# Staging the first half of the third output-projection chunk in separate buffers, with its PSUM free-count wait relaxed

A Trainium2 kernel in raw Bass, reviewed for correctness before it was run.

## The reference

~~~python
import math
import jax, jax.numpy as jnp
from jax import lax
import numpy as np
D_MODEL = 1024
BATCH = 1
SEQ = 256
DEPTH = 2
DEC_BATCH = 1
DEC_SEQ = 512
PAST_LEN = 128
N_MEM = 256
HY_WIDTH = 512
HY_CONV = 3
HY_EMB = 33
HY_BANDS = (HY_EMB - 1) // 2
HY_ORDER = 64
HY_DECAY_TARGET = 1e-2
HY_FAST_PCT = 0.3
HY_SLOW_PCT = 1.5
SSM_WIDTH = 512
SSM_HEAD_DIM = 64
SSM_HEADS = SSM_WIDTH // SSM_HEAD_DIM
SSM_GROUPS = 2
SSM_STATE = 128
SSM_CONV = 5
SSM_CHUNK = 128
BC_WIDTH = SSM_GROUPS * SSM_STATE
XBC_WIDTH = SSM_WIDTH + 2 * BC_WIDTH
MIX_WIDTH = HY_WIDTH + SSM_WIDTH
IN_WIDTH = 3 * HY_WIDTH + SSM_WIDTH + XBC_WIDTH + 2 * SSM_HEADS
XA_HEADS = 4
XA_HEAD_DIM = D_MODEL // XA_HEADS
D_FF = 4 * D_MODEL
EPS = 1e-5
kernel_name = "hyena_ssd_parallel_encoder"
f32 = jnp.float32
def rmsnorm(x, w):
    xf = x.astype(f32)
    y = xf * lax.rsqrt(jnp.mean(xf * xf, axis=-1, keepdims=True) + EPS) * w.astype(f32)
    return y.astype(x.dtype)
def centred_dwconv(x, w, b):
    K = w.shape[0]
    pad = K // 2
    L = x.shape[1]
    xp = jnp.pad(x, ((0, 0), (pad, pad), (0, 0)))
    return sum(xp[:, k:k + L] * w[k] for k in range(K)) + b
def hyena_filters(L, fw1, fb1, fw2, fb2, fw3, fb3, freq):
    t = jnp.linspace(0.0, 1.0, L, dtype=f32)[:, None]
    w = (2.0 * math.pi / L) * jnp.arange(L, dtype=f32)[:, None]
    f = jnp.linspace(1e-4, HY_BANDS - 1, HY_BANDS, dtype=f32)[None, :]
    feats = jnp.concatenate([t, jnp.cos(f * w), -jnp.sin(f * w)], axis=-1)
    fr = freq.astype(f32)
    h = jnp.sin(fr * (feats @ fw1.astype(f32) + fb1.astype(f32)))
    h = jnp.sin(fr * (h @ fw2.astype(f32) + fb2.astype(f32)))
    h = (h @ fw3.astype(f32) + fb3.astype(f32)).reshape(L, 2, HY_WIDTH)
    max_decay = math.log(HY_DECAY_TARGET) / HY_FAST_PCT
    min_decay = math.log(HY_DECAY_TARGET) / HY_SLOW_PCT
    deltas = jnp.abs(jnp.linspace(min_decay, max_decay, HY_WIDTH, dtype=f32))
    h = h * jnp.exp(-t * deltas)[:, None, :]
    return h[:, 0], h[:, 1]
def bidir_long_conv(u, h_fwd, h_bwd):
    L = u.shape[1]
    k = jnp.concatenate([h_fwd, jnp.zeros((1, h_fwd.shape[1]), f32), h_bwd[:0:-1]], axis=0)
    kf = jnp.fft.rfft(k, n=2 * L, axis=0)
    uf = jnp.fft.rfft(u.astype(f32), n=2 * L, axis=1)
    return jnp.fft.irfft(uf * kf[None], n=2 * L, axis=1)[:, :L]
def segsum_exp(a):
    q = a.shape[-1]
    cs = jnp.cumsum(a, axis=-1)
    diff = cs[..., :, None] - cs[..., None, :]
    mask = jnp.tril(jnp.ones((q, q), dtype=bool))
    return jnp.where(mask, jnp.exp(jnp.where(mask, diff, 0.0)), 0.0)
def ssd_scan(x, dt, A, B, C):
    b, l, h, p = x.shape
    g, n = B.shape[2], B.shape[3]
    r = h // g
    q = SSM_CHUNK
    c = l // q
    xd = (x.astype(f32) * dt[..., None]).reshape(b, c, q, g, r, p)
    dA = (dt * A.astype(f32)).reshape(b, c, q, g, r).transpose(0, 3, 4, 1, 2)
    Bc = B.astype(f32).reshape(b, c, q, g, n)
    Cc = C.astype(f32).reshape(b, c, q, g, n)
    a_cs = jnp.cumsum(dA, axis=-1)
    Lmat = segsum_exp(dA)
    cb = jnp.einsum("bclgn,bcsgn->bgcls", Cc, Bc)
    y_diag = jnp.einsum("bgrcls,bcsgrp->bclgrp", cb[:, :, None] * Lmat, xd)
    decay_states = jnp.exp(a_cs[..., -1:] - a_cs)
    states = jnp.einsum("bcsgn,bgrcs,bcsgrp->bcgrpn", Bc, decay_states, xd)
    chunk_decay = jnp.exp(a_cs[..., -1])
    def step(hstate, inp):
        s, d = inp
        return hstate * d[..., None, None] + s, hstate
    h0 = jnp.zeros((b, g, r, p, n), f32)
    _, prev = lax.scan(step, h0, (jnp.moveaxis(states, 1, 0), jnp.moveaxis(chunk_decay, -1, 0)))
    prev = jnp.moveaxis(prev, 0, 1)
    y_off = jnp.einsum("bclgn,bcgrpn,bgrcl->bclgrp", Cc, prev, jnp.exp(a_cs))
    return (y_diag + y_off).reshape(b, l, h, p)
def hybrid_mixer(u, p, i):
    b, L, _ = u.shape
    proj = u @ p["w_in"][i]
    o1 = 3 * HY_WIDTH
    o2 = o1 + SSM_WIDTH
    o3 = o2 + XBC_WIDTH
    hy = centred_dwconv(proj[..., :o1], p["hy_conv_w"][i], p["hy_conv_b"][i])
    x0, x1, v = jnp.split(hy, 3, axis=-1)
    h_fwd, h_bwd = hyena_filters(L, p["hy_fw1"][i], p["hy_fb1"][i], p["hy_fw2"][i], p["hy_fb2"][i],
                                 p["hy_fw3"][i], p["hy_fb3"][i], p["hy_sin_freq"][i])
    z = (v * x1).astype(f32)
    z = bidir_long_conv(z, h_fwd, h_bwd) + z * p["hy_bias"][i].astype(f32)
    y_hy = rmsnorm(x0.astype(f32) * z, p["hy_norm"][i])
    gate = proj[..., o1:o2]
    xbc = jax.nn.silu(centred_dwconv(proj[..., o2:o3], p["ssm_conv_w"][i], p["ssm_conv_b"][i]))
    xs = xbc[..., :SSM_WIDTH].reshape(b, L, SSM_HEADS, SSM_HEAD_DIM)
    Bm = xbc[..., SSM_WIDTH:SSM_WIDTH + BC_WIDTH].reshape(b, L, SSM_GROUPS, SSM_STATE)
    Cm = xbc[..., SSM_WIDTH + BC_WIDTH:].reshape(b, L, SSM_GROUPS, SSM_STATE)
    dt = jax.nn.softplus(proj[..., o3:].astype(f32).reshape(b, L, 2, SSM_HEADS)
                         + p["ssm_dt_bias"][i].astype(f32))
    A = -jnp.exp(p["ssm_A_log"][i].astype(f32))
    y_f = ssd_scan(xs, dt[:, :, 0], A[0], Bm, Cm)
    y_b = ssd_scan(xs[:, ::-1], dt[:, ::-1, 1], A[1], Bm[:, ::-1], Cm[:, ::-1])[:, ::-1]
    y_ssm = y_f + y_b + xs.astype(f32) * p["ssm_D"][i].astype(f32)[:, None]
    y_ssm = rmsnorm(y_ssm.reshape(b, L, SSM_WIDTH) * jax.nn.silu(gate.astype(f32)), p["ssm_norm"][i])
    y = jnp.concatenate([y_hy, y_ssm], axis=-1).astype(u.dtype)
    return y @ p["w_out"][i]
def memory_cross_attention(u, mem_n, w_q, w_kv, w_o):
    b, L, _ = u.shape
    m = mem_n.shape[1]
    q = (u @ w_q).reshape(b, L, XA_HEADS, XA_HEAD_DIM)
    kv = (mem_n @ w_kv).reshape(b, m, 2, XA_HEADS, XA_HEAD_DIM)
    k, v = kv[:, :, 0], kv[:, :, 1]
    s = jnp.einsum("bqhd,bkhd->bhqk", q.astype(f32), k.astype(f32)) * (XA_HEAD_DIM ** -0.5)
    a = jax.nn.softmax(s, axis=-1)
    o = jnp.einsum("bhqk,bkhd->bqhd", a, v.astype(f32)).reshape(b, L, D_MODEL).astype(u.dtype)
    return o @ w_o
def trunk(x, mem, p):
    for i in range(DEPTH):
        x = x + hybrid_mixer(rmsnorm(x, p["norm_mix"][i]), p, i).astype(x.dtype)
        x = x + memory_cross_attention(rmsnorm(x, p["norm_xattn"][i]), rmsnorm(mem, p["norm_mem"][i]),
                                       p["w_q"][i], p["w_kv"][i], p["w_o"][i]).astype(x.dtype)
        hdn = rmsnorm(x, p["norm_mlp"][i]) @ p["w_up"][i]
        x = x + (jnp.square(jax.nn.relu(hdn)) @ p["w_down"][i]).astype(x.dtype)
    return rmsnorm(x, p["norm_final"])
def setup_inputs(seed: int = 0) -> dict:
    key = jax.random.key(seed)
    ks = iter(jax.random.split(key, 40))
    def nrm(shape, scale):
        return scale * jax.random.normal(next(ks), shape, f32)
    def gain(shape):
        return 1.0 + nrm(shape, 0.02)
    dt0 = jnp.exp(jax.random.uniform(next(ks), (DEPTH, 2, SSM_HEADS), f32, math.log(1e-3), math.log(1e-1)))
    dt_bias = dt0 + jnp.log(-jnp.expm1(-dt0))
    a_log = jnp.log(jax.random.uniform(next(ks), (DEPTH, 2, SSM_HEADS), f32, 1.0, 16.0))
    return {
        "x_prompt": nrm((BATCH, SEQ, D_MODEL), 1.0),
        "x_sample": nrm((DEC_BATCH, DEC_SEQ, D_MODEL), 1.0),
        "mem_prompt": nrm((BATCH, N_MEM, D_MODEL), 1.0),
        "mem_sample": nrm((DEC_BATCH, N_MEM, D_MODEL), 1.0),
        "norm_mix": gain((DEPTH, D_MODEL)),
        "w_in": nrm((DEPTH, D_MODEL, IN_WIDTH), D_MODEL ** -0.5),
        "hy_conv_w": nrm((DEPTH, HY_CONV, 3 * HY_WIDTH), HY_CONV ** -0.5),
        "hy_conv_b": nrm((DEPTH, 3 * HY_WIDTH), 0.02),
        "hy_fw1": nrm((DEPTH, HY_EMB, HY_ORDER), HY_EMB ** -0.5),
        "hy_fb1": nrm((DEPTH, HY_ORDER), 0.02),
        "hy_fw2": nrm((DEPTH, HY_ORDER, HY_ORDER), HY_ORDER ** -0.5),
        "hy_fb2": nrm((DEPTH, HY_ORDER), 0.02),
        "hy_fw3": nrm((DEPTH, HY_ORDER, 2 * HY_WIDTH), HY_ORDER ** -0.5),
        "hy_fb3": nrm((DEPTH, 2 * HY_WIDTH), 0.02),
        "hy_sin_freq": gain((DEPTH, HY_ORDER)),
        "hy_bias": nrm((DEPTH, HY_WIDTH), 0.1),
        "hy_norm": gain((DEPTH, HY_WIDTH)),
        "ssm_conv_w": nrm((DEPTH, SSM_CONV, XBC_WIDTH), SSM_CONV ** -0.5),
        "ssm_conv_b": nrm((DEPTH, XBC_WIDTH), 0.02),
        "ssm_dt_bias": dt_bias,
        "ssm_A_log": a_log,
        "ssm_D": gain((DEPTH, SSM_HEADS)),
        "ssm_norm": gain((DEPTH, SSM_WIDTH)),
        "w_out": nrm((DEPTH, MIX_WIDTH, D_MODEL), MIX_WIDTH ** -0.5),
        "norm_xattn": gain((DEPTH, D_MODEL)),
        "norm_mem": gain((DEPTH, D_MODEL)),
        "w_q": nrm((DEPTH, D_MODEL, D_MODEL), D_MODEL ** -0.5),
        "w_kv": nrm((DEPTH, D_MODEL, 2 * D_MODEL), D_MODEL ** -0.5),
        "w_o": nrm((DEPTH, D_MODEL, D_MODEL), D_MODEL ** -0.5),
        "norm_mlp": gain((DEPTH, D_MODEL)),
        "w_up": nrm((DEPTH, D_MODEL, D_FF), D_MODEL ** -0.5),
        "w_down": nrm((DEPTH, D_FF, D_MODEL), D_FF ** -0.5),
        "norm_final": gain((D_MODEL,)),
    }
def reference(x_prompt, x_sample, mem_prompt, mem_sample, norm_mix, w_in, hy_conv_w, hy_conv_b,
              hy_fw1, hy_fb1, hy_fw2, hy_fb2, hy_fw3, hy_fb3, hy_sin_freq, hy_bias, hy_norm,
              ssm_conv_w, ssm_conv_b, ssm_dt_bias, ssm_A_log, ssm_D, ssm_norm, w_out,
              norm_xattn, norm_mem, w_q, w_kv, w_o, norm_mlp, w_up, w_down, norm_final):
    p = dict(norm_mix=norm_mix, w_in=w_in, hy_conv_w=hy_conv_w, hy_conv_b=hy_conv_b,
             hy_fw1=hy_fw1, hy_fb1=hy_fb1, hy_fw2=hy_fw2, hy_fb2=hy_fb2, hy_fw3=hy_fw3, hy_fb3=hy_fb3,
             hy_sin_freq=hy_sin_freq, hy_bias=hy_bias, hy_norm=hy_norm,
             ssm_conv_w=ssm_conv_w, ssm_conv_b=ssm_conv_b, ssm_dt_bias=ssm_dt_bias, ssm_A_log=ssm_A_log,
             ssm_D=ssm_D, ssm_norm=ssm_norm, w_out=w_out,
             norm_xattn=norm_xattn, norm_mem=norm_mem, w_q=w_q, w_kv=w_kv, w_o=w_o,
             norm_mlp=norm_mlp, w_up=w_up, w_down=w_down, norm_final=norm_final)
    y_prompt = trunk(x_prompt, mem_prompt, p)
    y_sample = trunk(x_sample, mem_sample, p)
    return (y_prompt, y_sample)
_drawn_inputs = setup_inputs
def setup_inputs(seed=0):
    import zlib
    import numpy as np
    out = dict(_drawn_inputs(seed))
    spreads = {}
    factors = {'hy_sin_freq': 3.323,
     'hy_norm': 3.898,
     'ssm_D': 8.0,
     'ssm_norm': 3.972,
     'norm_xattn': 8.0,
     'norm_mem': 8.0,
     'norm_mlp': 2.688,
     'norm_final': 2.743}
    for name, (base, spread) in spreads.items():
        noise = np.random.default_rng([zlib.crc32(name.encode()), seed]).standard_normal(out[name].shape)
        drawn = base * np.exp(spread * noise) if base else spread * noise
        out[name] = __import__('jax').numpy.asarray(drawn.astype(out[name].dtype))
    for name, factor in factors.items():
        out[name] = (out[name] * factor).astype(out[name].dtype)
    return out
~~~

## The kernel before

This version deadlocked:

~~~text
DeadlockException: Deadlock detected!
simulate(): machine quiescent with 14 timeline(s) still parked — deadlock:
  core 0 I-14306: parked on SemWait { wait: SyncWait { sync_type: semaphore, id: 136, ant_name: Some("stat_bc"), wait_mode: sem_ge_reg, wait_value: None, wait_reg: Some("DVE_tmp_14298") }, receive_overhead_ns: 7 }
  core 0 I-14307: parked on DeviceAcquire { device: Engine { engine: DVE, component: WAIT_STAGE }, role: OTHER, parts: DeviceParts { mask: 65535, mode: 0 } }
  core 0 I-14309: parked on DeviceAcquire { device: Engine { engine: DVE, component: WAIT_STAGE }, role: OTHER, parts: DeviceParts { mask: 65535, mode: 0 } }
  core 0 I-14310: parked on DeviceAcquire { device: Engine { engine: DVE, component: WAIT_STAGE }, role: OTHER, parts: DeviceParts { mask: 65535, mode: 0 } }
  core 0 I-14312: parked on DeviceAcquire { device: Engine { engine: DVE, component: WAIT_STAGE }, role: OTHER, parts: DeviceParts { mask: 65535, mode: 0 } }
  core 0 I-14313: parked on DeviceAcquire { device: Engine { engine: DVE, component: WAIT_STAGE }, role: OTHER, parts: DeviceParts { mask: 65535, mode: 0 } }
  core 0 I-14315: parked on DeviceAcquire { device: Engine { engine: DVE, component: WAIT_STAGE }, role: OTHER, parts: DeviceParts { mask: 65535, mode: 0 } }
  core 0 I-14317: parked on DeviceAcquire { device: Engine { engine: DVE, component: WAIT_STAGE }, role: OTHER, parts: DeviceParts { mask: 65535, mode: 0 } }
[cut]
~~~

Parts that the change does not touch are left out, as marked.

~~~python
from contextlib import ExitStack
import numpy as np
import concourse.bass as bass
from concourse import mybir
F32 = mybir.dt.float32
F32R = mybir.dt.float32r
ALU = mybir.AluOpType
ACT = mybir.ActivationFunctionType
AX = mybir.AxisListType
P = 128
DEPTH = 2
D = 1024
KT = D // P
LP, LS = 256, 512
T = LP + LS
TT = T // P
NMEM = 256
M2 = 2 * NMEM
HY = 512
SSM = 512
HEADS = 8
GROUPS = 2
XH = 4
XD = D // XH
QUARTERS = 4
EPS = 1e-5
NEG = -1e30
SEQS = ((0, 2), (2, 6))
SEGS = ((0, LP), (LP, T))
C_IN, C_GATE, C_OUT, C_V0, C_K, C_V1, C_Q, C_O, C_MLP = 0, 20, 24, 32, 36, 44, 48, 56, 64
CH = C_MLP + 16 * QUARTERS
AHEAD = 2
T_IN, T_OUT, T_K, T_Q, T_O, T_MLP = 0, 20, 28, 36, 44, 52
TILES = T_MLP + 64
N_FEAT, N_WIN, N_FWD, N_INV = 0, 1, 4, 10
DFT = N_INV + 3
_off = 0
PAR = {}
# ... lines 39 to 44 left out
NPAR = _off
CONST = {n: i * P for i, n in enumerate(("ident", "upper", "lower", "maskf", "maskb", "ones"))}
# ... lines 47 to 50 left out
NCONST = CONST["head"] + 4
TWO_PI = 2 * np.pi
PI_PARTS = []
# ... lines 54 to 59 left out
ROUND = 1.5 * 2 ** 23
V_LAYER = 286
# ... lines 62 to 68 left out
def build_trunk(nc, xT, memT, wstream, dft, fw3, params, consts, yT):
    ctx = ExitStack()
    with ctx:
        def sem(name):
            return ctx.enter_context(nc.semaphore(name))
        BASE = 16512
        TB = 4 * KT * T
        oX, oA, oB = BASE, BASE + TB, BASE + 3 * TB
        oRAW = BASE + 5 * TB
        oHI = oRAW + AHEAD * 4096
        oLO = oHI + 2 * 4096
        at = [oLO + 2 * 4096]
# ... lines 81 to 89 left out
        X = place("X", [P, KT, T], oX)
        A_hi, A_lo = place("A_hi", [P, KT, T], oA, F32R), place("A_lo", [P, KT, T], oA + TB, F32R)
        B_hi, B_lo = place("B_hi", [P, KT, T], oB, F32R), place("B_lo", [P, KT, T], oB + TB, F32R)
        raw = place("raw", [P, AHEAD, D], oRAW)
        whi, wlo = place("whi", [P, 2, D], oHI, F32R), place("wlo", [P, 2, D], oLO, F32R)
        cst = small("cst", [P, NCONST])
        par = small("par", [P, NPAR])
# ... lines 97 to 100 left out
        rmem_bc = small("rmem_bc", [P, M2])
        stat = small("stat", [P, 4, 8])
        rcol, rmem = small("rcol", [P, 8]), small("rmem", [P, 4])
        dt_, dA, cum, ecum, wst, dec = (small(n, [P, 2, TT, HEADS]) for n in
                                        ("dt_", "dA", "cum", "ecum", "wst", "dec"))
        negA = small("negA", [P, 16])
        oE = at[0]
        oRING = oE + 24576 + 4 * 3104
        assert oRING + 8192 <= 229344, oE
        zf = place("zf", [P, 4, T], oB)
        x0f = place("x0f", [P, 4, T], oB + 12288)
        ysum = place("ysum", [P, TT, SSM], oB + 24576)
        xsf = place("xsf", [P, 4, T], oB + 36864)
        expd = [place(f"expd{i}", [P, 4, P], oB + 36864 + 2048 * i) for i in range(4)]
        wmat = [place(f"wmat{i}", [P, 4, P], oB + 36864 + 8192 + 2048 * i) for i in range(2)]
        gate = place("gate", [P, TT, SSM], oB + 36864)
        bcf = place("bcf", [P, 4, T], oE)
        pad = [place(f"pad{i}", [P, 774], oE + 24576 + 3104 * i) for i in range(2)]
        tap = [place(f"tap{i}", [P, 774], oE + 24576 + 6208 + 3104 * i) for i in range(2)]
        ztok = place("ztok", [P, TT, HY], oE + 24576)
        ring = place("ring", [P, 2, D], oRING)
        cum2 = place("cum2", [P, 2, P], oRING)
        cumT = place("cumT", [P, 2, P], oRING + 1024, F32R)
        wide = place("wide", [P, 2, 4, P], oRING + 2048, F32R)
        ident_r = place("ident_r", [P, P], oRING + 6144, F32R)
        mask_r = place("mask_r", [P, 2, P], oRING + 6656, F32R)
        group_r = place("group_r", [P, 12], oRING + 7680, F32R)
        ncum = place("ncum", [P, 2, TT, HEADS], oRING + 7744)
        hpa, hpb = place("hpa", [P, 3, 2, HY], oA + 12288), place("hpb", [P, 3, 2, HY], oE)
        spa, spb = place("spa", [P, 3, 2, HY], oA + 36864), place("spb", [P, 3, 2, HY], oB)
        win = place("win", [P, 3, D], oA + 24576)
        fw3_fwd, fw3_bwd = rbc[0:66, 0:HY], sq[0:66, 256:256 + HY]
        fw3_sum, fw3_dif = rmem_bc[0:66, 0:HY], rbc[0:66, 0:HY]
        xtok = place("xtok", [P, TT, SSM], oE + 12288)
        btok = place("btok", [P, TT, GROUPS, P], oRING)
        hst = place("hst", [P, 2, SSM], oE + 24576)
        xw = [place(f"xw{i}", [P, SSM], oE + 24576 + 4096 + 2048 * i) for i in range(2)]
        tmp = place("tmp", [P, SSM], oRING + 6144)
        ysf = place("ysf", [P, 4, T], oE + 12288)
        yh_sq = [sq, place("yh_sq1", [P, T], oA + 7 * 3072), place("yh_sq2", [P, T], oA + 6 * 3072), rbc]
        dtf = place("dtf", [P, T], oB)
        cbs = sq[:, 0:256].rearrange("p (a b) -> p a b", a=2)
        dtw = place("dtw", [P, 4, 96], oB + 3072)
# ... lines 144 to 154 left out
        outs = place("outs", [P, KT, T], oB)
        mem_sq = place("mem_sq", [P, 2, M2], oRING)
        mem_acc = place("mem_acc", [P, M2], oRING + 4096)
        x_sq = place("x_sq", [P, KT, T], oB)
        q_sample = place("q_sample", [P, 4, LS // 2], oE)
# ... lines 160 to 164 left out
        def hp(t, part):
            return (hpa, hpb)[t in (1, 4, 5)][:, (2, 2, 0, 1, 0, 1)[t], part, :]
        def sp_(tile, part):
            return (spa, spb)[tile in (2, 3, 5)][:, (0, 1, 0, 1, 2, 2)[tile], part, :]
        xa, xb, xm = (A_hi, A_lo), (B_hi, B_lo), (m_hi, m_lo)
        G = [ctx.enter_context(nc.psum_tensor(f"G{i}", [P, 1024], F32)) for i in range(2)]
        M = [ctx.enter_context(nc.psum_tensor(f"M{i}", [P, 1024], F32)) for i in range(2)]
        PS, OUT_BANKS = (G[0], G[1], M[0]), (0, 1, 2, 1, 0, 1, 0, 1)
        MB = [M[0][:, 0:512], M[0][:, 512:1024], M[1][:, 0:512], M[1][:, 512:1024]]
        GB = [G[0][:, 0:512], G[0][:, 512:1024], G[1][:, 0:512], G[1][:, 512:1024]]
# ... lines 175 to 228 left out
        NORMS = 5
# ... lines 230 to 235 left out
        STEPS = ((0, 2, 3), (1, 5, 4), (0, 3, 4), (1, 4, 3), (0, 4, 5), (1, 3, 2), (0, 0, 1), (1, 1, 0))
        STARTS = (0, 1, 6, 7)
        NS = len(STEPS)
        TILE_ORDER = (0, 1, 4, 5, 2, 3)
        Z_TILES = (((3, 5), (2, 4)), ((3, 5), (2, 4)), ((0,), (1,)), ((1,), (0,)), ((2,), (5,)), ((4,), (3,)))
        K_BANKS, S_BANK, O_BANK = ((MB[0], MB[1]), (MB[2], MB[3])), MB[0], MB[1]
        Z_BANKS = ((GB[0], GB[1]), (GB[2], GB[3]))
        INV_SAMPLE = MB
        INV_PROMPT = [GB[j // 2][:, (j % 2) * 256:(j % 2) * 256 + 256] for j in range(4)]
        Y_BANKS = (GB[0], GB[1])
        B_BANKS = (MB[0], MB[1], MB[0])
# ... lines 247 to 252 left out
        def _(sp):
            sp.dma_start(cst[:, :], consts).then_inc(s_cst, 16)
            for i in range(4):
                if i < AHEAD:
                    sp.dma_start(raw[:, i, :], wstream[i]).then_inc(raw_in[i], 16)
                sp.dma_start(X[:, 2 * i:2 * i + 2, :],
                             xT[2 * i * P:(2 * i + 2) * P, :].rearrange("(k p) t -> p k t", p=P)).then_inc(x_in[i], 16)
            sp.dma_start(par[:, :], params[0]).then_inc(s_par, 16)
            def chunks(L, first, number):
                with sp.Fori(0, number // AHEAD) as i:
                    for s in range(AHEAD):
                        c = L * CH + i * AHEAD + (first + s)
                        sp.wait_ge(hi_done, c * 2 + 2)
                        sp.dma_start(raw[:, s, :], wstream[c + AHEAD]).then_inc(raw_in[s], 16)
            with sp.Fori(0, DEPTH) as L:
                sp.dma_start(ring[0:33, 0, 0:T], dft[N_FEAT][0:33, 0:T]).then_inc(ring_in[0], 16)
# ... lines 269 to 273 left out
                for k in range(2):
                    c = L * CH + C_GATE + 2 + k
                    if k == 1:
                        sp.wait_ge(chunk_used, L * CH + (C_GATE + 2))
                        for n in range(3):
                            sp.dma_start(win[:, n, :], dft[N_WIN + n]).then_inc(win_in, 16)
                    sp.wait_ge(hi_done, c * 2 + 2)
                    sp.dma_start(raw[:, k, :], wstream[c + AHEAD]).then_inc(raw_in[k], 16)
                for n in range(N_FWD, N_INV):
                    u = n - 2
# ... lines 284 to 294 left out
                for k in range(KT):
                    c = L * CH + C_OUT + k
                    sp.wait_ge(hi_done, c * 2 + 2)
                    sp.dma_start(raw[:, k % AHEAD, :], wstream[c + AHEAD]).then_inc(raw_in[k % AHEAD], 16)
                    if k < 2:
                        sp.wait_ge(fw_mm, L * 6 + 6)
                    else:
                        sp.wait_ge(m_lod, L * KT + k - 1)
                    sp.dma_start(mraw[:, k % 2, :], memT[k * P:(k + 1) * P, :]).then_inc(mem_in[k % 2], 16)
                chunks(L, C_V0, CH - C_V0)
                sp.wait_ge(xg_mix, L * KT + 2 * KT)
                sp.dma_start(par[:, :], params[L + 1]).then_inc(s_par, 16)
            for k in range(KT):
                sp.wait_ge(out_r, k + 1)
                sp.dma_start(yT[k * P:(k + 1) * P, :], outs[:, k, :]).then_inc(out_done, 16)
            sp.wait_ge(out_done, KT * 16)
        @block.gpsimd
        def _(pool):
            for c in range(DEPTH * CH):
                for h in range(2):
                    part = slice(h * 512, (h + 1) * 512)
                    pool.wait_ge(neg_done, 2 * c + h + 1)
                    pool.dma_start(wlo[:, c % 2, part], wstream[c][:, part],
                                   accum_op=ALU.add).then_inc(lo_in[c % 2][h], 16)
        @block.scalar
        def _(act):
            def split(s, c=None):
                for h in range(2):
                    part = slice(h * 512, (h + 1) * 512)
                    if c is not None:
                        act.wait_ge((half_used, chunk_used)[h], c + 1)
                    act.activation(wlo[:, s, part], raw[:, s, part], ACT.Copy, scale=-1.0).then_inc(neg_done, 1)
                    act.activation(whi[:, s, part], raw[:, s, part], ACT.Copy).then_inc(hi_done, 1)
            def high_part(L, c):
                s = (c + 2) % AHEAD
                act.wait_ge(raw_in[s], L * (CH // AHEAD * 16) + 16 * ((c + 2) // AHEAD + 1))
                split(s, L * CH + c)
            def gained(m, ready, dst_hi, gain, sq_n):
                act.wait_ge(*ready)
                act.activation(dst_hi[:, m, :], X[:, m, :], ACT.Copy, scale=gain).then_inc(g_hi, 1)
                act.wait_ge(acc_step, sq_n + 1)
                act.activation(sq[:, 0:T], X[:, m, :], ACT.Square).then_inc(sq_done, 1)
            def std(value, cols=TT, load=False):
                if load:
                    act.preload_act_table(ACT.Sqrt)
                act.wait_ge(st_var, value)
                act.activation(stat[:, 1, 0:cols], stat[:, 0, 0:cols], ACT.Sqrt).then_inc(st_std, 1)
            for m in range(KT):
                if m in (0, 2):
                    act.wait_ge(raw_in[m // 2], 16)
                    split(m // 2)
                if m == 0:
                    act.wait_ge(s_cst, 16)
                if m % 2 == 0:
                    act.wait_ge(x_in[m // 2], 16)
                act.activation(A_hi[:, m, :], X[:, m, :], ACT.Copy, scale=c_("g_first", m, m + 1)).then_inc(g_hi, 1)
            for m in range(KT):
                act.activation(x_sq[:, m, :], X[:, m, :], ACT.Square).then_inc(pre_sq, 1)
            with act.Fori(0, DEPTH) as L:
                act.wait_ge(s_par, L * 16 + 16)
                act.activation(wdt_hi[:, :], par_("wdt", 0, 128), ACT.Copy).then_inc(wdt_h, 1)
                act.activation(negA[:, :], par_("alog", 0, 16), ACT.Exp).then_inc(wdt_h, 1)
                for j in range(20):
                    high_part(L, C_IN + j)
                    if j == 8:
                        act.wait_ge(cum_t, L + 1)
                        act.activation(cumT[:, :, :], MB[2][:, 128:384].rearrange("p (d l) -> p d l", d=2),
                                       ACT.Copy).then_inc(cum_hi, 1)
                    if j == 0:
                        std(L * NORMS + 1, TT, True)
                    if j in (6, 7):
                        for t in ((0, 1, 2, 3), (4, 5))[j - 6]:
                            act.wait_ge(x_t, L * 9 + (t + 1))
                            act.activation(xtok[:, t, :], MB[t % 4], ACT.Copy).then_inc(x_c, 1)
                    if j < 8:
                        dst = xsf[:, j, :] if j < 4 else bcf[:, j - 4, :]
# ... lines 371 to 386 left out
                    if j >= 8:
                        n = j - 8
                        act.wait_ge(ssd_mm, L * 12 + (n + 1))
                        if n >= 2:
                            act.wait_ge(ssd_w, L * 12 + (n - 1))
                        act.activation(cbs[:, n % 2, :], MB[0][:, 0:P], ACT.Copy).then_inc(cb_c, 1)
                        t, g = n // 2, n % 2
                        for d in range(2):
# ... lines 395 to 398 left out
                def copy_b(i):
                    act.wait_ge(x_t, L * 9 + (7 + i))
                    act.activation(btok[:, 2 * i:2 * i + 2, :, :], B_BANKS[i].rearrange("p (t g n) -> p t g n", t=2, g=2),
                                   ACT.Copy).then_inc(x_c, 1)
                def first_state(s):
                    act.wait_ge(st_mm, L * 8 + (s + 1))
                    act.activation(hst[:, STEPS[s][0], :], S_BANK, ACT.Copy).then_inc(h_up, 1)
                def gates(t):
                    if t < TT - 1:
                        act.wait_ge(gate_mm, L * (TT - 1) + (t + 1))
                    else:
                        act.wait_ge(chunk_used, L * CH + (C_GATE + 4))
                    act.activation(gate[:, t, :], gate_bank(t), ACT.Silu, scale=rcol[:, t:t + 1]).then_inc(gate_ev, 1)
                def copy_z(t):
                    act.wait_ge(z_t, L * TT + t + 1)
                    act.activation(ztok[:, t, :], MB[t % 4], ACT.Copy).then_inc(z_c, 1)
                def copy_k(j, part):
                    act.wait_ge(fk_mm, L * 12 + (2 * j + part + 1))
                    act.activation(sp_(TILE_ORDER[j], part), K_BANKS[j % 2][part], ACT.Copy).then_inc(k_cp, 1)
                def scale_y(t):
                    act.activation(ysum[:, t, :], ysum[:, t, :], ACT.Copy, scale=stat[:, 2, t:t + 1]).then_inc(ys_n, 1)
                def copy_y(t):
                    act.wait_ge(ys_t, L * TT + t + 1)
                    act.activation(ysf[:, :, t * P:(t + 1) * P], Y_BANKS[t % 2].rearrange("p (j t) -> p j t", j=4),
                                   ACT.Copy).then_inc(ys_c, 1)
                def copy_odd(n, dst, banks):
                    half = dst.shape[2]
                    for j in range(4):
                        if n:
                            act.wait_ge(inv_mm, L * 8 + (5 + j))
                        elif j == 0:
                            act.wait_ge(inv_mm, L * 8 + 2)
                        act.activation(dst[:, j, :], banks[j][:, half:2 * half], ACT.Copy).then_inc(q_cp, 1)
                act.preload_act_table(ACT.Silu)
                high_part(L, C_GATE)
# ... lines 434 to 436 left out
                first_state(1)
                high_part(L, C_GATE + 1)
                high_part(L, C_GATE + 2)
                act.wait_ge(ssd_y, L * 12 + 12)
                gates(0)
# ... lines 442 to 445 left out
                for t in (3, 4, 5):
                    gates(t)
                high_part(L, C_GATE + 3)
                act.preload_act_table(ACT.Sqrt)
                for t in range(TT):
# ... lines 451 to 462 left out
                scale_y(3)
                copy_k(0, 1)
                scale_y(4)
                scale_y(5)
                copy_k(1, 0)
                copy_y(0)
                copy_y(1)
                copy_k(1, 1)
                copy_y(2)
                copy_y(3)
                act.wait_ge(nyq_mm, L + 1)
                act.activation(acc[0:1, 0:HY], GB[2][0:1, :], ACT.Copy).then_inc(nyq, 1)
                act.activation(acc[32:33, 0:HY], GB[3][0:1, :], ACT.Copy).then_inc(nyq, 1)
                copy_y(4)
                copy_y(5)
                act.wait_ge(ys_c, L * TT + TT)
                for j in range(4):
                    act.activation(A_hi[:, j, :], ysf[:, j, :], ACT.Copy, scale=par_("snorm", j)).then_inc(ys_hi, 1)
                for j in range(2, 6):
                    for part in range(2):
                        copy_k(j, part)
                copy_odd(0, q_prompt, INV_PROMPT)
                for n, (a, b) in ((0, SEGS[0]), (4, SEGS[1])):
                    if n:
                        copy_odd(1, q_sample, INV_SAMPLE)
                    for j in range(4):
                        act.wait_ge(yh_r, L * 8 + (n + j + 1))
                        act.activation(yh_sq[j][:, a:b], yf[:, j, a:b], ACT.Square).then_inc(yh_s, 1)
                std(L * NORMS + 2)
                for j in range(4):
                    act.wait_ge(yh_n, L * 4 + j + 1)
                    act.activation(A_hi[:, 4 + j, :], yf[:, j, :], ACT.Copy).then_inc(yh_hi, 1)
                for m in range(KT):
                    high_part(L, C_OUT + m)
                    gained(m, (psum_free, L * TILES + (T_OUT + m + 3)), B_hi, par_("g_xa", m), L * 24 + m)
                    act.wait_ge(mem_in[m % 2], L * 64 + 16 * (m // 2 + 1))
                    act.activation(m_hi[:, m, :], mraw[:, m % 2, :], ACT.Copy, scale=par_("g_mem", m)).then_inc(m_hid, 1)
                    if m >= 2:
                        act.wait_ge(mem_s, L * KT + (m - 1))
                    act.activation(mem_sq[:, m % 2, :], mraw[:, m % 2, :], ACT.Square).then_inc(mem_q, 1)
                for m in range(16):
                    high_part(L, C_V0 + m)
                    if m in (3, 15):
                        h = m // 15
                        if h == 0:
                            std(L * NORMS + 3, 4)
                            act.wait_ge(st_rc, L * NORMS + 3)
                        for t in range(4):
                            act.activation(vt[:, t, h * 512:(h + 1) * 512], MB[t], ACT.Copy,
                                           scale=rmem[:, t:t + 1]).then_inc(v_ev, 1)
                def exps(h):
                    for i in range(3):
                        act.wait_ge(sc_max, L * 12 + (3 * h + i + 1))
                        if h >= 2:
                            act.wait_ge(p_t, L * 12 + (3 * (h - 2) + i + 1))
                        for t in (2 * i, 2 * i + 1):
                            act.activation(prob[h % 2][:, t, :], sc_bank(t), ACT.Exp, bias=stat[:, 2, t:t + 1],
                                           scale=1.0 / 16.0, accum_out=stat[:, 3, t:t + 1]).then_inc(p_exp, 1)
                for m in range(8):
                    if m == 7:
                        act.preload_act_table(ACT.Exp)
                        exps(0)
                    high_part(L, C_Q + m)
                    if m == 0:
                        std(L * NORMS + 4)
                for h in range(XH):
                    for i in range(3):
                        act.wait_ge(p_t, L * 12 + (3 * h + i + 1))
                        if h >= 2 and i == 0:
                            act.wait_ge(o_mm, L * 8 + 2 * (h - 1))
                        act.activation(probT[h % 2][:, :, i * 256:(i + 1) * 256],
                                       tr_bank(i).rearrange("p (k t) -> p k t", k=2), ACT.Copy).then_inc(p_tc, 1)
                    if h + 1 < XH:
                        exps(h + 1)
                    for i in range(2):
                        act.wait_ge(o_mm, L * 8 + (2 * h + i + 1))
                        act.activation(B_hi[:, 2 * h + i, :], G[i][:, 256:1024], ACT.Copy).then_inc(o_hi, 1)
                for m in range(KT):
                    high_part(L, C_O + m)
                    gained(m, (psum_free, L * TILES + (T_O + m + 3)), A_hi, par_("g_mlp", m), L * 24 + (8 + m))
                def mlp_up(Lq, Lt, Lh, q0):
                    for m in range(8):
                        s = (m + 2) % AHEAD
                        act.wait_ge(raw_in[s], Lq * (16 // AHEAD) + 16 * ((m + 2) // AHEAD + 1))
                        split(s, Lq + m)
                        if q0 and m == 0:
# ... lines 549 to 551 left out
                        act.wait_ge(h_sq, Lh + (m + 1))
                        act.activation(B_hi[:, m, :], hidf[m % 2][:, :], ACT.Copy).then_inc(h_hi, 1)
                def mlp_down(Lq, last):
                    for m in range(8):
                        s = (m + 10) % AHEAD
                        act.wait_ge(raw_in[s], Lq * (16 // AHEAD) + 16 * ((m + 10) // AHEAD + 1))
                        split(s, Lq + (m + 8))
                        if last:
# ... lines 560 to 569 left out
        def blocks(pe, L, n):
# ... lines 571 to 581 left out
            for d in range(2):
                out = MB[2 + d].rearrange("p (h l) -> p h l", h=4)
                pe.matmul(out, group_r[:, n:n + 1].to_broadcast([P, P]), wide[:, d, :, :], start=True, stop=False)
                last = pe.matmul(out, ident_r[:, :], mask_r[:, d:d + 1, :].to_broadcast([P, 4, P]), start=False, stop=True)
            last.then_inc(ssd_mm, 1)
        def diag(pe, L, n):
# ... lines 588 to 595 left out
            last.then_inc(ssd_y, 1)
        def scores(pe, L, h):
            for t in range(TT):
                if h >= 1 and t % 2 == 0:
                    pe.wait_ge(p_exp, L * 24 + (6 * (h - 1) + t + 2))
                m0 = 0 if t < 2 else NMEM
                for k in range(2):
                    last = pe.matmul(sc_bank(t), q_at(2 * h + k)[:, t * P:(t + 1) * P], kf[:, 2 * h + k, m0:m0 + NMEM],
                                     start=(k == 0), stop=(k == 1))
                if t % 2:
                    last.then_inc(sc_mm, 1)
        @block.tensor
        def _(pe):
            mm, turn = pe.matmul, pe.transpose
            def three(out, a_hi, a_lo, b_hi, b_lo, start, stop):
                mm(out, a_hi, b_hi, start=start, stop=False)
                mm(out, a_hi, b_lo, start=False, stop=False)
                return mm(out, a_lo, b_hi, start=False, stop=stop)
            def half_in(c, s, h):
                pe.wait_ge(hi_done, c * 2 + (h + 1))
                pe.wait_ge(lo_in[s][h], c * 8 + (16 - 8 * s))
            def tile(c, slot, t, tp, src, ready=None, hook=None, cols=SEGS, ks=(0, KT), hook_at=None):
                if ks[0] == 0:
                    pe.wait_ge(psum_free, t + 1)
                for k in range(*ks):
                    if k in (0, 4):
                        half_in(c, slot, k // 4)
                    if hook is not None and k in (hook_at or (4,)):
                        hook()
                    if ready is not None:
                        pe.wait_ge(ready[0], ready[1] + (k + 1))
                    w_hi, w_lo = (w[:, slot, k * P:(k + 1) * P] for w in (whi, wlo))
                    for w, parts in ((w_hi, src), (w_lo, src[:1])):
                        for a, b in cols:
                            out = PS[tp][:, 256 + a:256 + b] if len(cols) == 2 else PS[tp][:, 512:1024]
                            for p in parts:
                                last = mm(out, w, p[:, k, a:b], start=(k == 0 and w is w_hi and p is parts[0]),
                                          stop=(k == KT - 1 and w is w_lo))
                    if k == 3:
                        last.then_inc(half_used, 1)
                if ks[1] == KT:
                    last.then_inc(chunk_used, 1)
            def stat_sum(cols=TT, squares=acc, bank=MB[0]):
                for t in range(cols):
                    last = mm(bank[:, t:t + 1], squares[:, t * P:(t + 1) * P], c_("ones", 0, 1), start=True, stop=True)
                last.then_inc(st_sum, 1)
            def stat_bcast(value, r, cols=TT, dst=M[1][:, 256:1024]):
                pe.wait_ge(st_rc, value)
                for t in range(cols):
                    last = mm(dst[:, t * P:(t + 1) * P], r[:, t:t + 1].to_broadcast([P, P]), ident,
                              start=True, stop=True)
                last.then_inc(st_bc, 1)
            pe.wait_ge(s_cst, 16)
            with pe.Fori(0, DEPTH) as L:
                def project(j, ready=None, hook=None, hook_at=None):
                    tile(L * CH + j, j % 2, L * TILES + j, j % 2, xa, ready, hook, hook_at=hook_at)
                def hidden(i):
                    if i == 1:
# ... lines 654 to 657 left out
                    else:
                        pe.wait_ge(f_sin, L * 2 + 1)
                        wgt, src_ = par_("fw2", 0, P, 64), acc[0:64, :]
                    for a, b in SEGS:
                        last = mm(M[1][:, 256 + a:256 + b], wgt, src_[:, a:b], start=True, stop=True)
                    last.then_inc(f_mm, 1)
# ... lines 664 to 675 left out
                pe.wait_ge(wdt_l, L + 1)
                for a, b in SEGS:
                    for k in range(KT):
                        w_hi, w_lo = (w[:, k * 16:(k + 1) * 16] for w in (wdt_hi, wdt_lo))
# ... lines 680 to 872 left out
                def inverse_sample(i, tab):
                    for jj in range(4):
                        for part in range(2):
                            sine = part == 0 if i < 2 else part == 1
                            last = mm(INV_SAMPLE[jj][:, part * 256:(part + 1) * 256],
                                      sp_(i, int(sine))[:, jj * P:(jj + 1) * P], tab[:, part * 256:(part + 1) * 256],
                                      start=(i == 0 and part == 0), stop=(i == 3 and part == 1))
                        if i == 3 or jj == 3:
                            last.then_inc(inv_mm, 1)
                pe.wait_ge(itab_in, L * 48 + 48)
                pe.wait_ge(k_cp, L * 12 + 12)
                inverse_sample(0, itab[:, 0, 0:512])
                pe.wait_ge(bank_f, L * 6 + 5)
                for jj in range(4):
                    for part in range(2):
                        for i in range(2):
                            o = (2 * part + i) * P
                            last = mm(INV_PROMPT[jj][:, part * P:(part + 1) * P],
                                      sp_(4 + i, int(part != i))[:, jj * P:(jj + 1) * P], itab[:, 2, o:o + P],
                                      start=(i == 0), stop=(i == 1))
                last.then_inc(inv_mm, 1)
                inverse_sample(1, itab[:, 0, 512:1024])
                inverse_sample(2, itab[:, 1, 0:512])
                pe.wait_ge(bank_f, L * 6 + 6)
                inverse_sample(3, itab[:, 1, 512:1024])
                def out_tile(m, ks, ready=None, hook=None, hook_at=None):
                    tile(L * CH + (C_OUT + m), m % 2, L * TILES + (T_OUT + m), OUT_BANKS[m], xa, ready, hook, SEGS, ks, hook_at)
                steps_out = iter((0, 1))
                def hyena_stat():
                    if next(steps_out) == 0:
                        pe.wait_ge(yh_a, L * 2 + 2)
                        stat_sum(TT, acc, MB[2])
                    else:
                        stat_bcast(L * NORMS + 2, rcol)
                pe.wait_ge(yh_r, L * 8 + 4)
                out_tile(0, (0, 4), (y_rdy, L * 8))
                out_tile(1, (0, 4))
                hyena_stat()
                pe.wait_ge(yh_r, L * 8 + 6)
                out_tile(2, (0, 4), None, hyena_stat, (2,))
                out_tile(0, (4, 8), (y_rdy, L * 8))
                out_tile(1, (4, 8))
                out_tile(2, (4, 8))
                for m in range(3, KT):
                    out_tile(m, (0, 8))
                def values(h):
                    for i in range(4):
                        c = (C_V0, C_V1)[h] + i
                        for kk in range(2):
# ... lines 922 to 925 left out
                            for t in range(4):
                                tk = slice(t * P, (t + 1) * P)
                                last = three(MB[t], m_hi[:, k, tk], m_lo[:, k, tk],
                                             whi[:, c % 2, kk * 512:(kk + 1) * 512], wlo[:, c % 2, kk * 512:(kk + 1) * 512],
                                             k == 0, k == KT - 1)
                            if kk == 0:
# ... lines 932 to 938 left out
                for j in range(8):
                    tile(L * CH + C_K + j, j % 2, L * TILES + T_K + j, j % 2, xm, None,
                         (lambda: stat_bcast(L * NORMS + 3, rmem, 4, GB[0])) if j == 0 else None, ((0, M2),))
                pe.wait_ge(v_ev, L * 8 + 4)
                values(1)
                for j in range(8):
                    hook = (lambda: stat_bcast(L * NORMS + 4, rcol)) if j == 1 else None
                    tile(L * CH + C_Q + j, j % 2, L * TILES + T_Q + j, j % 2, xb,
                         (xg_att, L * KT) if j == 0 else None, hook)
                    if j == 0:
                        pe.wait_ge(v_ev, L * 8 + 8)
# ... lines 950 to 1006 left out
        def _(dve):
# ... lines 1008 to 1010 left out
            def f(ap):
                return ap.bitcast(F32)
            def variance(value, cols=TT, scale=1.0 / D, bank=MB[0]):
                dve.wait_ge(st_sum, value)
                ts(stat[:, 0, 0:cols], bank[:, 0:cols], scale, EPS, ALU.mult, ALU.add).then_inc(st_var, 1)
            def one_over(value, r, cols=TT):
                dve.wait_ge(st_std, value)
                dve.reciprocal(r[:, 0:cols], stat[:, 1, 0:cols]).then_inc(st_rc, 1)
                dve.wait_ge(st_rc, value)
            def spread(value, dst, src=M[1][:, 256:1024]):
                dve.tensor_copy(dst[:, 0:src.shape[1]], src).then_inc(st_rbc, 1)
                dve.wait_ge(st_rbc, value)
            def statistics(value, spreads):
# ... lines 1024 to 1027 left out
            def add_square(n, m):
# ... lines 1029 to 1033 left out
                dve.wait_ge(acc_step, n + 2)
            def residual(c, t, tp, m, dst=None, gain=None, ready=None, n_hi=None, n_sq=None):
                dve.wait_ge(chunk_used, c + 1)
                dve.wait_ge(psum_free, t + 2)
                tt(X[:, m, :], X[:, m, :], PS[tp][:, 256:1024], ALU.add).then_inc(psum_free, 1)
                if dst is None:
                    return
                dve.wait_ge(psum_free, t + 3)
                dve.wait_ge(g_hi, n_hi + 1)
                stt(out=dst[1][:, m, :], in0=X[:, m, :], scalar=gain, in1=f(dst[0][:, m, :]),
                    op0=ALU.mult, op1=ALU.subtract).then_inc(ready, 1)
                add_square(n_sq, m)
            dve.memset(stat[:, 0, :], 0.0).then_inc(psum_free, 1)
# ... lines 1047 to 1062 left out
            with dve.Fori(0, DEPTH) as L:
# ... lines 1064 to 1091 left out
                def filter_args(i):
# ... lines 1093 to 1097 left out
                    for part in PI_PARTS:
                        link(stt(out=a, in0=n, scalar=-part, in1=a, op0=ALU.mult, op1=ALU.add))
                    ts(a, a, 3.1415925, -3.1415925, ALU.min, ALU.max).then_inc(f_arg, 1)
                def project(j):
                    if j < 8:
# ... lines 1103 to 1133 left out
                link(ts(e_, x_, -1.0, None, ALU.mult))
                tt(e_, e_, x_, ALU.min).then_inc(dt_abs, 1)
                filter_args(2)
                project(5)
# ... lines 1138 to 1385 left out
                def mlp_up(c, t, h):
                    for m in range(8):
# ... lines 1388 to 1391 left out
                        tt(B_lo[:, m, :], hidf[m % 2][:, :], f(B_hi[:, m, :]), ALU.subtract).then_inc(h_lo, 1)
                def mlp_down(c, t, last=False):
                    for m in range(8):
                        if last:
# ... lines 1396 to 1433 left out
def parameters(i):
    out = np.zeros((DEPTH + 1, P, NPAR), np.float32)
    def put(n, name, a):
        out[n, :a.shape[0], PAR[name]:PAR[name] + a.shape[1]] = a
    def cols(v):
        return v.reshape(-1, P).T
    for n in range(DEPTH):
# ... lines 1441 to 1551 left out
def kernel(**inputs):
# ... lines 1553 to 1565 left out
    args = [nc.dram_tensor(n, a.shape, F32, kind="ExternalInput").ap() for n, a in arrays.items()]
    yT = nc.dram_tensor("yT", (D, T), F32, kind="ExternalOutput").ap()
# ... lines 1568 to 1572 left out
~~~

## The change

The output projection starts three tiles on the first four K blocks, so that the tensor engine has work while the hyena norm is computed. The third tile's first half-chunk is now split into spare buffers `wxh` and `wxl` in the idle ring area, ahead of the norm, instead of waiting for a slot of `whi`/`wlo`. As that tile writes the third PSUM pair `M[0]`, its `psum_free` wait is lowered to the one tile 1 already meets. The later chunk counts stay as they were.

~~~diff
--- before.py
+++ after.py
@@ -118,8 +118,9 @@
         pad = [place(f"pad{i}", [P, 774], oE + 24576 + 3104 * i) for i in range(2)]
         tap = [place(f"tap{i}", [P, 774], oE + 24576 + 6208 + 3104 * i) for i in range(2)]
         ztok = place("ztok", [P, TT, HY], oE + 24576)
         ring = place("ring", [P, 2, D], oRING)
+        wxh, wxl = place("wxh", [P, 512], oRING, F32R), place("wxl", [P, 512], oRING + 2048, F32R)
         cum2 = place("cum2", [P, 2, P], oRING)
         cumT = place("cumT", [P, 2, P], oRING + 1024, F32R)
         wide = place("wide", [P, 2, 4, P], oRING + 2048, F32R)
         ident_r = place("ident_r", [P, P], oRING + 6144, F32R)
@@ -313,23 +314,24 @@
             for c in range(DEPTH * CH):
                 for h in range(2):
                     part = slice(h * 512, (h + 1) * 512)
                     pool.wait_ge(neg_done, 2 * c + h + 1)
-                    pool.dma_start(wlo[:, c % 2, part], wstream[c][:, part],
+                    low = wxl[:, :] if c % CH == C_OUT + 2 and h == 0 else wlo[:, c % 2, part]
+                    pool.dma_start(low, wstream[c][:, part],
                                    accum_op=ALU.add).then_inc(lo_in[c % 2][h], 16)
         @block.scalar
         def _(act):
-            def split(s, c=None):
-                for h in range(2):
+            def split(s, c=None, halves=(0, 1)):
+                for h in halves:
                     part = slice(h * 512, (h + 1) * 512)
                     if c is not None:
                         act.wait_ge((half_used, chunk_used)[h], c + 1)
                     act.activation(wlo[:, s, part], raw[:, s, part], ACT.Copy, scale=-1.0).then_inc(neg_done, 1)
                     act.activation(whi[:, s, part], raw[:, s, part], ACT.Copy).then_inc(hi_done, 1)
-            def high_part(L, c):
+            def high_part(L, c, halves=(0, 1)):
                 s = (c + 2) % AHEAD
                 act.wait_ge(raw_in[s], L * (CH // AHEAD * 16) + 16 * ((c + 2) // AHEAD + 1))
-                split(s, L * CH + c)
+                split(s, L * CH + c, halves)
             def gained(m, ready, dst_hi, gain, sq_n):
                 act.wait_ge(*ready)
                 act.activation(dst_hi[:, m, :], X[:, m, :], ACT.Copy, scale=gain).then_inc(g_hi, 1)
                 act.wait_ge(acc_step, sq_n + 1)
@@ -480,8 +482,11 @@
                     act.activation(A_hi[:, j, :], ysf[:, j, :], ACT.Copy, scale=par_("snorm", j)).then_inc(ys_hi, 1)
                 for j in range(2, 6):
                     for part in range(2):
                         copy_k(j, part)
+                act.wait_ge(raw_in[0], L * (CH // AHEAD * 16) + 16 * ((C_OUT + 2) // AHEAD + 1))
+                act.activation(wxl[:, :], raw[:, 0, 0:512], ACT.Copy, scale=-1.0).then_inc(neg_done, 1)
+                act.activation(wxh[:, :], raw[:, 0, 0:512], ACT.Copy).then_inc(hi_done, 1)
                 copy_odd(0, q_prompt, INV_PROMPT)
                 for n, (a, b) in ((0, SEGS[0]), (4, SEGS[1])):
                     if n:
                         copy_odd(1, q_sample, INV_SAMPLE)
@@ -492,9 +497,9 @@
                 for j in range(4):
                     act.wait_ge(yh_n, L * 4 + j + 1)
                     act.activation(A_hi[:, 4 + j, :], yf[:, j, :], ACT.Copy).then_inc(yh_hi, 1)
                 for m in range(KT):
-                    high_part(L, C_OUT + m)
+                    high_part(L, C_OUT + m, (1,) if m == 0 else (0, 1))
                     gained(m, (psum_free, L * TILES + (T_OUT + m + 3)), B_hi, par_("g_xa", m), L * 24 + m)
                     act.wait_ge(mem_in[m % 2], L * 64 + 16 * (m // 2 + 1))
                     act.activation(m_hi[:, m, :], mraw[:, m % 2, :], ACT.Copy, scale=par_("g_mem", m)).then_inc(m_hid, 1)
                     if m >= 2:
@@ -613,9 +618,9 @@
                 return mm(out, a_lo, b_hi, start=False, stop=stop)
             def half_in(c, s, h):
                 pe.wait_ge(hi_done, c * 2 + (h + 1))
                 pe.wait_ge(lo_in[s][h], c * 8 + (16 - 8 * s))
-            def tile(c, slot, t, tp, src, ready=None, hook=None, cols=SEGS, ks=(0, KT), hook_at=None):
+            def tile(c, slot, t, tp, src, ready=None, hook=None, cols=SEGS, ks=(0, KT), hook_at=None, aside=False):
                 if ks[0] == 0:
                     pe.wait_ge(psum_free, t + 1)
                 for k in range(*ks):
                     if k in (0, 4):
@@ -624,8 +629,10 @@
                         hook()
                     if ready is not None:
                         pe.wait_ge(ready[0], ready[1] + (k + 1))
                     w_hi, w_lo = (w[:, slot, k * P:(k + 1) * P] for w in (whi, wlo))
+                    if aside:
+                        w_hi, w_lo = (w[:, k * P:(k + 1) * P] for w in (wxh, wxl))
                     for w, parts in ((w_hi, src), (w_lo, src[:1])):
                         for a, b in cols:
                             out = PS[tp][:, 256 + a:256 + b] if len(cols) == 2 else PS[tp][:, 512:1024]
                             for p in parts:
@@ -895,9 +902,10 @@
                 inverse_sample(2, itab[:, 1, 0:512])
                 pe.wait_ge(bank_f, L * 6 + 6)
                 inverse_sample(3, itab[:, 1, 512:1024])
                 def out_tile(m, ks, ready=None, hook=None, hook_at=None):
-                    tile(L * CH + (C_OUT + m), m % 2, L * TILES + (T_OUT + m), OUT_BANKS[m], xa, ready, hook, SEGS, ks, hook_at)
+                    t = L * TILES + (T_OUT + (m if m > 2 else min(m, 1)))
+                    tile(L * CH + (C_OUT + m), m % 2, t, OUT_BANKS[m], xa, ready, hook, SEGS, ks, hook_at, m == 2 and ks[0] == 0)
                 steps_out = iter((0, 1))
                 def hyena_stat():
                     if next(steps_out) == 0:
                         pe.wait_ge(yh_a, L * 2 + 2)
~~~

## The check

The check is the build for the chip, then a run in the instruction-level simulator with its race detector on. The run must end, and the outputs must be finite and agree with the reference within bounds. The ways it can end:

A. it passes
B. a data race: two accesses to the same memory (SBUF, PSUM or DRAM) that nothing orders, a PSUM bank conflict among them
C. a semaphore race: a wait that different increments can meet, or an increment or clear that is not ordered with a wait and can change what the wait sees
D. deadlock or hang: instructions wait on each other for ever, whether the build finds the cycle, the simulator stops, or the run times out
E. NaN or inf turns up in an output or on the way
F. wrong values: finite, but they differ from the reference by more than the check allows
G. a read of memory that was never written or still holds another tile's data, or an access out of bounds
H. the build refuses the kernel: no space, an operand or instruction that the hardware rules do not allow, or a check of the builder such as low-precision accumulation
I. the chip stops the program with an error

## The review, before the run

**The old cycle.** `out_tile(2, (0, 4), ...)` needed chunk 26 half 0 (`C_OUT + 2`). ACT split that half only after `yh_n`, which needs the `stat_bcast` hooked at k=2 of the same tile. It also waited for `psum_free` from tile 0, which was unfinished. Both edges are gone. ACT now stages the half before `copy_odd(0, ...)`, and tile 2 waits only for T_OUT+2.

**Counts on ACT.** `high_part(L, C_GATE + 3)` completes chunk 25, so `hi_done` and `neg_done` stand at 52 (layer 0). The staged half makes 53. `high_part(..., (1,))` makes 54 after `chunk_used` ≥ 25. The order is still one half after another, and SP's refill at `hi_done` ≥ 54 is safe for `raw[:, 0]`. The `raw_in[0]` wait is 16*(13+1), the same value as before. SP issues that load after the inverse tables, which PE needs in any case before `copy_odd` can proceed.

**Ring area.** `wxh` and `wxl` cover oRING to oRING+4096, which is ring slot 0. With u = n-2, slot 0 last holds table n=8, used at j=4. ACT has waited for `fk_mm` of j=5, so these reads appear finished; the PE lines are not shown. `mem_sq` overlays both buffers. Its first write follows ACT's `chunk_used` wait on tile 0, which PE finishes after tile 2's first half. This is ordered.

**PSUM.** Tile 2 writes `M[0]` after `yh_r` ≥ L*8+6, which should cover sample banks 0 and 1. The norm sum and broadcast use `M[1]`. Tile 3 waits for tile 1's evacuation, tile 4 for tile 2's, and so on, which fits `OUT_BANKS`. The second half of tile 2 uses slot 0 half 1 with its own waits, and `aside` is false there.

**Shapes and dtypes.** `wxh`/`wxl` are [P,512] F32R, indexed by k 0..3. The accumulate DMA has the same shape as before.

**Least trusted: `lo_in[0][0]`.** Pool still executes `.then_inc(lo_in[c % 2][h], 16)`, so the staged half of chunk 26 shares its semaphore with chunk 24 half 0.

Normally the next DMA on this semaphore cannot be issued before PE has consumed the previous one. ACT waits for `half_used` ≥ c+1, PE raises that after its `lo_in` wait for c, and only then does `neg_done` let Pool issue chunk c+2. The staged split has no `half_used` wait. It runs after `fk_mm` and `raw_in`, while PE first waits for chunk 24 in `out_tile(0, (0, 4), ...)`, after the inverse transform.

In numbers, the semaphore is at 192 after chunk 22. Chunk 24 takes it to 208 and chunk 26 to 224. PE waits for 24*8+16 = 208 before reading `wlo[:, 0, 0:512]`. Pool may issue chunk 26 with only `neg_done` ≥ 53, and nothing has observed chunk 24's completion. Either DMA's 16 increments, or a mix, can meet 208.

The Trainium skill's page "DMA: Bandwidth & Descriptors" says that two in-flight DMAs sharing a semaphore defeat a partial count, and that one queue does not order completions. Issuing both from Pool is therefore no cure.

The rest of the kernel keeps one semaphore per slot in flight: `x_in[i]`, `mem_in[k % 2]`, `raw_in[s]`. Where several DMAs share one, as with `itab_in`, the visible wait is for the full total of 48. The staged half could have its own semaphore, or Pool could first wait for chunk 24. In time chunk 24 lands long before, so values would probably be right, but the ordering is not there.

Chances: A 0.13, B 0.08, C 0.66, D 0.06, E 0.01, F 0.03, G 0.01, H 0.01, I 0.01

Forecast: C

## The result

The version failed with a semaphore race.

~~~text
SemaphoreRace: PE (I-5949) waits for semaphore $120 lo_in0_0 >= 208, which can be met by Pool (I-571) (incremented it to 208) and also by Pool (I-579) (incremented it to 224): on hardware the wait may pass after either.
~~~

## The repair

A later version passed the same check. Against the failing version:

~~~diff
--- before.py
+++ after.py
@@ -478,18 +478,19 @@
                 copy_y(4)
                 copy_y(5)
                 act.wait_ge(ys_c, L * TT + TT)
                 for j in range(4):
                     act.activation(A_hi[:, j, :], ysf[:, j, :], ACT.Copy, scale=par_("snorm", j)).then_inc(ys_hi, 1)
                 for j in range(2, 6):
                     for part in range(2):
                         copy_k(j, part)
                 act.wait_ge(raw_in[0], L * (CH // AHEAD * 16) + 16 * ((C_OUT + 2) // AHEAD + 1))
+                act.wait_ge(lo_in[0][0], L * (CH * 8) + (C_OUT * 8 + 16))
                 act.activation(wxl[:, :], raw[:, 0, 0:512], ACT.Copy, scale=-1.0).then_inc(neg_done, 1)
                 act.activation(wxh[:, :], raw[:, 0, 0:512], ACT.Copy).then_inc(hi_done, 1)
                 copy_odd(0, q_prompt, INV_PROMPT)
                 for n, (a, b) in ((0, SEGS[0]), (4, SEGS[1])):
                     if n:
                         copy_odd(1, q_sample, INV_SAMPLE)
                     for j in range(4):
                         act.wait_ge(yh_r, L * 8 + (n + j + 1))
                         act.activation(yh_sq[j][:, a:b], yf[:, j, a:b], ACT.Square).then_inc(yh_s, 1)
~~~

## Why

**The fault.** The cause is the staged split in the ACT stream, placed before `copy_odd(0, q_prompt, INV_PROMPT)`:

`act.activation(wxl[:, :], raw[:, 0, 0:512], ACT.Copy, scale=-1.0).then_inc(neg_done, 1)`

It lets Pool issue the accumulate DMA for chunk 26 half 0 without anything having observed the DMA for chunk 24 half 0. Both raise the same semaphore, because Pool still ends each DMA with `.then_inc(lo_in[c % 2][h], 16)`.

**Arithmetic, layer 0.** `C_OUT` is 24, so the third projection chunk is 26. Even chunks raise `lo_in[0][0]` by 16 each, which gives 192 after chunk 22, 208 after chunk 24 and 224 after chunk 26. `half_in` makes PE wait for `c * 8 + (16 - 8 * s)`, which is 24*8+16 = 208 for chunk 24. Those are the numbers in the message: 208 from Pool (I-571) and 224 from Pool (I-579).

**Why it used to be ordered.** An ordinary half 0 goes through `split`, which runs `act.wait_ge((half_used, chunk_used)[h], c + 1)`. For chunk 26 that meant `half_used` ≥ 25. PE raises that count only after its `lo_in` wait for chunk 24, so Pool's next DMA on the semaphore could not start earlier.

**What the change removed.** The staged split writes `wxl` and `wxh`, so it has no slot of `wlo` to wait for and takes no `half_used` wait. `neg_done` stands at 52 after chunk 25. The staged half makes it 53, which is exactly Pool's `2 * c + h + 1` for c = 26, h = 0. PE reaches its wait for 208 only in `out_tile(0, (0, 4), ...)`, after the inverse transform. Chunks 24 and 26 can therefore be in flight together, and the increments of either can meet 208.

**The repair.** It is one line, and nothing in it is unrelated:

`act.wait_ge(lo_in[0][0], L * (CH * 8) + (C_OUT * 8 + 16))`

In layer 0 this is 208. At that point chunk 26 cannot have been issued, because Pool needs `neg_done` ≥ 53 and the next ACT instruction supplies it. So only chunk 24 can meet the wait. The order becomes: chunk 24 lands, ACT sees 208, `neg_done` reaches 53, Pool issues chunk 26. When chunk 26 first raises the semaphore, 208 already stands for chunk 24 alone, so PE's wait means what it should.

This is a real ordering, so it cures the fault. It adds no cycle: `high_part(L, C_GATE + 2)` split chunk 24 earlier in ACT's own stream. The later version passed, which also shows that the earlier deadlock is gone.

**Not settled.** The report names one wait with the layer-0 count. Layer 1 has the same pattern with 1024 added, and the repair's `L` term covers it, but no report for it is shown. The cost in time of the added wait is not shown. A separate semaphore for the staged half is another candidate; it would also need PE's wait for that half moved to it and the later `lo_in[0][0]` counts lowered by 16 per staged half, or those waits would never be met. It was not run.

## On a chip

It could: PE might pass the wait for 208 while part of chunk 24's accumulate has not landed, and would then use `wlo` values that still hold the bare negated weights. The Trainium skill's page "DMA: Bandwidth & Descriptors" reports stale reads on trn2 when two DMAs in flight shared one semaphore, and says that one queue does not order completions. No chip run of this kernel is shown, and chunk 24 is issued well before chunk 26, so the harm may be rare.

## The review in hindsight

The review forecast C and named the semaphore, the wait and both values. The deciding step was to ask what had kept one DMA at a time on `lo_in[0][0]`, to find the `half_used` wait in `split`, and to see that "The staged split has no `half_used` wait." The counts 192, 208 and 224 followed from `half_in`, and 208 and 224 match the tool's message.

It offered two cures, a separate semaphore or Pool first waiting for chunk 24. The actual repair puts the same wait on ACT, before the `neg_done` increment that releases Pool, which has the same effect.

The passing version agrees with its clearance of the ring overlay, PSUM pair `M[0]` and the `neg_done` and `hi_done` counts. No real flaw touches the verdict.

## What to carry to other kernels

When a step is moved to spare buffers so that it can run earlier, list everything its dropped buffer-reuse wait ordered. That wait may also have kept a shared completion semaphore to one DMA in flight. For each partial count on a DMA semaphore, check that the next DMA which raises it cannot be issued until someone has seen the earlier count. Issue from the same queue does not supply that order; the repair here added a wait for the earlier DMA's full count ahead of the release of the second DMA.
